# A change to a kernel

A Trainium2 kernel in raw Bass. Each change is traced through the code before it is run; then its result is given, and at the end why.

## The inputs

From the reference program:

~~~python
D_MODEL = 1024
BATCH = 1
SEQ = 256
DEPTH = 2
N_EVEN = (DEPTH + 1) // 2
N_ODD = DEPTH // 2
A_WIDTH = D_MODEL // 2
A_GROUP = 128
A_GROUPS = A_WIDTH // A_GROUP
A_CHUNK = 128
LN_EPS = 1e-5
B_WIDTH = D_MODEL // 2
B_HEAD = 64
B_HEADS = B_WIDTH // B_HEAD
LORA_W = 64
LORA_A = 64
LORA_G = 128
GN_EPS = 64e-5
SHIFT_W = 3 * B_WIDTH + LORA_W + LORA_A + LORA_G
EVEN_IN = 2 * A_WIDTH + SHIFT_W
C_HEAD = 64
C_HEADS = D_MODEL // C_HEAD
C_PATTERNS = ((128, 1), (512, 4), (2048, 16))
Q_BLOCK = 128
NEG_INF = -1e30
D_FF = 2816
CONV_WIDTH = 3
RMS_EPS = 1e-6
N_EVEN_2 = (DEPTH + 1) // 2
N_ODD_2 = DEPTH // 2
N_SUB = 3
FFN_RES = 0.5
D_FF_2 = ((8 * D_MODEL // 3 + 127) // 128) * 128
POOL_WINDOWS = (2, 4, 8, 16)
POOL_GROUPS = len(POOL_WINDOWS)
POOL_DIM = D_MODEL // 2
POOL_GROUP_DIM = POOL_DIM // POOL_GROUPS
D_SSM = D_MODEL
SSD_HEADDIM = 64
SSD_HEADS = D_SSM // SSD_HEADDIM
SSD_GROUPS = 2
D_STATE = 128
CONV_K = 4
CONV_DIM = D_SSM + 2 * SSD_GROUPS * D_STATE
def setup_inputs(seed=0):
    out = dict(first_inputs(seed))
    for name, value in second_inputs(seed + 1).items():
        if name != "x":
            out[name + "_2"] = value
    for name, value in third_inputs(seed + 2).items():
        if name != "x":
            out[name + "_3"] = value
    return out
def setup_inputs(seed=0):
    import zlib
    import numpy as np
    out = dict(_drawn_inputs(seed))
    spreads = {}
    factors = {'ev_ln_g': 5.213,
     'ev_ln_b': 4.75,
     'ev_b_s': 3.521,
     'ev_w2': 6.523,
     'ev_a0': 2.914,
     'ev_k_k': 8.0,
     'ev_k_a': 6.025,
     'ev_gn_g': 6.441,
     'ev_gn_b': 5.47,
     'od_norm': 8.0,
     'pool_scale_2': 5.388,
     'ssd_conv_b_2': 6.823,
     'ssd_d_2': 6.97,
     'ssd_norm_g_2': 3.486,
     'mla_q_norm_g_2': 8.0,
     'mla_kv_norm_g_2': 7.605,
     'gla_out_norm_3': 3.205,
     'conv_b_3': 4.033}
    for name, (base, spread) in spreads.items():
        noise = np.random.default_rng([zlib.crc32(name.encode()), seed]).standard_normal(out[name].shape)
        drawn = base * np.exp(spread * noise) if base else spread * noise
        out[name] = jnp.asarray(drawn.astype(out[name].dtype))
    for name, factor in factors.items():
        out[name] = (out[name] * factor).astype(out[name].dtype)
    return out
~~~

## The kernel

This version passes the check below. Parts that the changes do not touch are left out, as marked.

~~~python
from contextlib import ExitStack
import numpy as np
import concourse.bass as bass
from concourse import mybir
F32 = mybir.dt.float32
F32R = mybir.dt.float32r
I32 = mybir.dt.int32
ALU = mybir.AluOpType
ACT = mybir.ActivationFunctionType
P = 128
T = 256
NCH = T // P
D = 1024
KD = D // P
# ... lines 15 to 50 left out
CONSTS = [("ident", 128), ("eps", 4), ("tri", 256), ("ones", 128), ("blk64", 128)]
# ... lines 52 to 59 left out
def shape_constants():
# ... lines 61 to 64 left out
    c[:, CCOL["ident"]:CCOL["ident"] + P] = np.eye(P)
    c[:, CCOL["ones"]:CCOL["ones"] + P] = 1
    c[:, CCOL["blk64"]:CCOL["blk64"] + P] = (s // 64) == (t // 64)
    for e, j in EPS_COL.items():
        c[:, CCOL["eps"] + j] = e
    out = {"const": c}
# ... lines 71 to 77 stand in the diff
    many = ((d >= 0) & (d <= 128)).astype(int) + ((d >= 0) & (d % 4 == 0)) + ((d >= 0) & (d % 16 == 0))
    bias = np.where(many > 0, np.log(np.maximum(many, 1)) * 8.0, -1e30)
    out["dil"] = np.concatenate([bias[:P, :P], bias[P:]], 1)
    bias = np.where(d >= 0, 0.0, -1e30)
# ... lines 82 to 87 left out
    out["mla"] = np.concatenate([bias[:P, :P], bias[P:], rot, invf[:, None]], 1)
    cnt = np.stack([1.0 / np.minimum(np.arange(T) + 1, w) for w in (2, 4, 8, 16)]).reshape(1, -1)
    sel = np.zeros((P, 16, P))
    sel[np.arange(16), np.arange(16)] = 1
    out["ssd"] = np.concatenate([np.tile(cnt, (P, 1)), sel.reshape(P, -1)], 1)
# ... lines 93 to 100 left out
    out["gla"] = np.concatenate([hot, middle], 1)
    return {k: np.ascontiguousarray(v, np.float32) for k, v in out.items()}
class Steps:
# ... lines 104 to 110 left out
    def at(self, name):
        return self.known[name] if self.known is not None else 1
def three_blocks(nc, dram, out, counts):
    S = Steps(counts)
    stack = ExitStack()
    with stack:
        def sb(name, shape, dt=F32):
            return stack.enter_context(nc.sbuf_tensor(name, shape, dt))
        def sem(name):
            return stack.enter_context(nc.semaphore(name))
        ring = sb("ring", [P, SLOTS, UNIT])
        w_hi = sb("w_hi", [P, SLOTS, UNIT], F32R)
        w_lo = sb("w_lo", [P, SLOTS, UNIT], F32R)
        x = sb("x", [P, KD, T])
        hf = sb("hf", [P, KD, T])
        root = sb("root", [P, 3])
        rtok = sb("rtok", [P, 2])
        twice_w = sb("twice_w", [P, 2, KD, 2])
        twice_g = sb("twice_g", [P, 2, KD])
        twice_root = sb("twice_root", [P, 4])
        twice_rtok = sb("twice_rtok", [P, 4])
        rms = sb("rms", [P, T])
        once = rms
        rstd = sb("rstd", [P, T])
        vec = sb("vec", [P, NVEC])
        const = sb("const", [P, NCONST])
        mod = sb("mod", [P, 144])
        modg = sb("modg", [P, 48])
        modr = sb("modr", [P, 48])
        mixed_size = 21504
        below = sb("below_mix", [P, 768])
# ... lines 142 to 167 left out
        mix = sb("mix", [P, mixed_size])
        h_hi = sb("h_hi", [P, KD, T], F32R)
        h_lo = sb("h_lo", [P, KD, T], F32R)
        ps = [stack.enter_context(nc.psum_tensor(f"ps{i}", [P, 512], F32)) for i in range(8)]
# ... lines 172 to 183 left out
        def after(name):
            return steps[name.split(":")[0]], S.at(name)
        def step(name):
            S.mark(name)
            return steps[name.split(":")[0]], 1
# ... lines 189 to 198 left out
        def carve(off, *shape):
            n = int(np.prod(shape))
            assert off + n <= mixed_size, (off, shape)
            v = mix[:, off:off + n]
            if len(shape) == 1:
                return v
            names = "abcde"[:len(shape)]
            return v.rearrange(f"p ({' '.join(names)}) -> p {' '.join(names)}", **dict(zip(names[1:], shape[1:])))
        ones, ident, blk64, tri = C("ones"), C("ident"), C("blk64"), C("tri", 256)
        eps_at = {e: const[:, CCOL["eps"] + j:CCOL["eps"] + j + 1] for e, j in EPS_COL.items()}
        order = [n for n, _, _ in STREAM]
        kind = {n: k for n, k, _ in STREAM}
        count = {n: c for n, _, c in STREAM}
# ... lines 212 to 224 left out
        def lo(dve, n, i=0):
            if not isinstance(i, int) or n < UNITS:
                dve.wait_ge(hi_ready, n + 1 + i * 3)
                dve.tensor_tensor(w_lo[:, n % SLOTS], ring[:, n % SLOTS], w_hi[:, n % SLOTS],
                                  ALU.subtract).then_inc(lo_ready[n % SLOTS], 1)
        def first_hi(act, half):
            cols = slice(half * UNIT // 2, (half + 1) * UNIT // 2)
            act.wait_ge(*((load_sem("w0"), 16) if half == 0 else (w_full[0], 16)))
            done = act.activation(w_hi[:, 0, cols], ring[:, 0, cols], ACT.Copy)
            done.then_inc(*(step("act:ev.whi") if half == 0 else (hi_ready, 1)))
        def first_lo(eng, half):
            cols = slice(half * UNIT // 2, (half + 1) * UNIT // 2)
            eng.wait_ge(*(after("act:ev.whi") if half == 0 else (hi_ready, 1)))
            done = eng.tensor_tensor(w_lo[:, 0, cols], ring[:, 0, cols], w_hi[:, 0, cols], ALU.subtract)
            done.then_inc(*(step("dve:ev.wlo") if half == 0 else (lo_ready[0], 1)))
        def unit_by_kind(pe, n):
            def block(kind, k):
                act, w = (h_lo if kind == "lo" else h_hi)[:, k], w_lo if kind == "w_lo" else w_hi
                for b in range(2):
                    c = (2 * k + b) * P
                    done = pe.matmul(ps[n][:, b * T:(b + 1) * T], w[:, n, c:c + P], act, start=kind == "hi" and b == 0 and k == 0,
                                     stop=kind == "w_lo" and b == 1 and k == KD - 1, skip_group_check=True)
# ... lines 247 to 264 left out
        def lo_half(dve, n, half):
            cols = slice(half * UNIT // 2, (half + 1) * UNIT // 2)
            if half == 0:
                dve.wait_ge(hi_ready, n + 1)
            done = dve.tensor_tensor(w_lo[:, n % SLOTS, cols], ring[:, n % SLOTS, cols], w_hi[:, n % SLOTS, cols],
                                     ALU.subtract)
            if half == 1:
# ... lines 272 to 276 left out
        def a_unit(pe, n, bank, i=0, blocks=2, ks=KD, parts=None, mid=None):
            pe.wait_ge(lo_ready[n % SLOTS], n // SLOTS + 1 + i)
            s = n % SLOTS
            if parts:
                for k in range(ks):
                    pe.wait_ge(*after(f"act:{parts}.hi{k}"))
                    for b in range(2):
                        c, o = (2 * k + b) * P, ps[bank][:, b * T:(b + 1) * T]
                        pe.matmul(o, w_hi[:, s, c:c + P], h_hi[:, k], start=b == 0 and k == 0, stop=False,
                                  skip_group_check=True)
                        pe.matmul(o, w_lo[:, s, c:c + P], h_hi[:, k], start=False, stop=False, skip_group_check=True)
                for k in range(ks):
                    if k % 2 == 0:
                        pe.wait_ge(*after(f"dve:{parts}.lo{k // 2}"))
                    for b in range(2):
                        c, o = (2 * k + b) * P, ps[bank][:, b * T:(b + 1) * T]
                        done = pe.matmul(o, w_hi[:, s, c:c + P], h_lo[:, k], start=False, stop=b == 1 and k == ks - 1,
                                         skip_group_check=True)
# ... lines 295 to 302 left out
        def a_unit_by_token(pe, n, bank):
            pe.wait_ge(lo_ready[n % SLOTS], n // SLOTS + 1)
            s = n % SLOTS
            for c in range(NCH):
                o = ps[bank][:, c * T:(c + 1) * T]
                for k in range(KD):
                    t = slice(c * P, (c + 1) * P)
# ... lines 310 to 316 left out
        def b_unit(pe, n, i, a_hi, a_lo, first, last, tag=None, far=False, banks=(2, 3, 4, 5), mid=None):
# ... lines 318 to 323 left out
            for kk, b in tiles:
# ... lines 325 to 327 left out
                done = product(pe, down_block(b, far, banks), (w_hi[:, s, c:c + P], w_lo[:, s, c:c + P]), a_hi(kk), a_lo(kk),
                               first and kk == 0 and (b % 2 == 0 or far and b == 7), last and kk == 1 and b % 2 == 1,
                               skip_group_check=True)
# ... lines 331 to 342 left out
        def norm_act_squares(act, tag, src, kb, eps, ready, dst=0):
            for q, (k, n) in enumerate(square_tiles(tag, kb)):
                for w in ready(q):
                    act.wait_ge(*w)
                act.activation(hf[:, dst + k:dst + k + n], src[:, k:k + n], ACT.Square).then_inc(*step(f"act:{tag}.sq{q}"))
# ... lines 348 to 374 left out
        def norm_pool(pool, tag):
            if tag in TWICE:
                return
            for q in range(3):
                pool.wait_ge(*after(f"act:{tag}.sq{q}"))
                pool.tensor_tensor(hf[:, 2 * q], hf[:, 2 * q], hf[:, 2 * q + 1],
                                   ALU.add).then_inc(*step(f"pool:{tag}.pair{q}"))
        def keep_warm(pe, n, bank=1, tag=None):
# ... lines 383 to 472 left out
        def norm_dve_parts(dve, tag, src, kb, gain, shift=None, dst=0, split=True, to=None):
# ... lines 474 to 479 left out
            for q in range(kb // 2 if split else 0):
# ... lines 481 to 484 left out
                else:
                    for j in range(2):
                        done = dve.scalar_tensor_tensor(out=h_lo[:, k + j], in0=hf[:, k + j], scalar=shift(k + j),
                                                        in1=h_hi[:, k + j], op0=ALU.add, op1=ALU.subtract)
                done.then_inc(*step(f"dve:{tag}.lo{q}"))
        DOWN_BANKS = {"dil": (2, 3, 0, 1), "mla": (2, 3, 0, 1)}
        def residual_dve(dve, tag, last_unit, factor=None, between=None):
            if tag in TWICE:
                dve.wait_ge(*after(f"dve:{tag}.re7"))
            for q, (k, n) in enumerate(square_tiles(tag, KD)):
                if q == 1 and between is not None:
# ... lines 496 to 499 left out
                for b in range(k, k + n):
                    o = down_block(b, far, banks)
                    if factor is None and n == 1:
                        done = dve.tensor_tensor(x[:, b], o, x[:, b], ALU.add)
                    elif factor is not None:
                        done = dve.scalar_tensor_tensor(out=x[:, b], in0=o, scalar=factor(b), in1=x[:, b],
                                                        op0=ALU.mult, op1=ALU.add)
                if factor is None and n == 2:
# ... lines 508 to 510 left out
            if between is not None:
# ... lines 512 to 592 left out
        m_sum = sb("m_sum", [P, 4])
# ... lines 594 to 646 left out
        def ffn_act(act, name):
            f = int(name[3:])
            conv = name in conv_ffns
            def up(m, n, i):
                e = m % 2
                act.wait_ge(unit_done, n + 1 + i * 3)
                if conv:
# ... lines 654 to 657 left out
                    for half in range(2):
                        done = act.activation(acc[:, e, half], ps[e][:, half * T:(half + 1) * T], ACT.Identity,
                                              scale=vat("fcw" + name[3:], 88 + 22 * half + m + i * 2),
                                              bias=vat("fcb" + name[3:], 22 * half + m + i * 2))
# ... lines 662 to 682 left out
        def ffn_dve(dve, name):
            f = int(name[3:])
            conv = name in conv_ffns
            def up(m, n, i):
                e = m % 2
                if conv:
# ... lines 689 to 691 left out
                    for half in range(2):
                        dve.scalar_tensor_tensor(out=acc[:, e, half, 1:T], in0=zs[:, e, half, 0:T - 1],
                                                 scalar=vat("fcw" + name[3:], 44 + 22 * half + m + i * 2),
                                                 in1=acc[:, e, half, 1:T], op0=ALU.mult,
                                                 op1=ALU.add).then_inc(taps_done, 1)
                    for half in range(2):
                        dve.wait_ge(taps_done, k + half + 1 + i * 8)
                        dve.scalar_tensor_tensor(out=acc[:, e, half, 2:T], in0=zs[:, e, half, 0:T - 2],
                                                 scalar=vat("fcw" + name[3:], 22 * half + m + i * 2),
                                                 in1=acc[:, e, half, 2:T], op0=ALU.mult,
# ... lines 702 to 713 left out
                if name in dve_alone:
                    dve.wait_ge(ghi_done, 22 * f + m + 1 + i * 2)
                    dst, src = (g_lo[:, m], g_hi[:, m]) if isinstance(i, int) else (g_lo[:, m + 2 * i], g_hi[:, m + 2 * i])
                    dve.tensor_tensor(dst, gf[:, e], src, ALU.subtract).then_inc(glo_done, 1)
# ... lines 718 to 734 left out
        def ffn_pool(pool, name):
            f = int(name[3:])
            def up(m, n, i):
                pool.wait_ge(ghi_done, 22 * f + m + 1 + i * 2)
                dst, src = (g_lo[:, m], g_hi[:, m]) if isinstance(i, int) else (g_lo[:, m + 2 * i], g_hi[:, m + 2 * i])
                pool.tensor_tensor(dst, gf[:, m % 2], src, ALU.subtract).then_inc(glo_done, 1)
# ... lines 741 to 748 left out
        EB, EW = 5632, 9216
# ... lines 750 to 754 left out
        ev_xc = carve(EW, 4, T)
        ev_sq = carve(EW + 1024, 4, T)
        ev_vtok = carve(EW + 2048, NCH, 512)
        ev_ws = carve(EW + 3072, 4, P)
        ev_ya = carve(EW + 6656, 4, T)
        ev_w2a2 = carve(EW + 4608, 512)
        ev_g2 = carve(EW + 5120, 512)
        ev_rows = carve(EW + 5632, 2, 512)
        ev_sg = carve(EW + 6656, NCH, 512)
        ev_a = carve(EW + 9728, 4, T)
        ev_kk = carve(EW + 10752, 4, T)
# ... lines 766 to 768 left out
        ev_ar = carve(EW, 4, NCH, 2, P)
        ev_be = carve(EW + 2048, 4, NCH, P)
        ev_ka = carve(EW + 3072, 4, NCH, P)
        ev_v = carve(EW + 4096, NCH, 512)
# ... lines 773 to 781 stand in the diff
        ev_z = carve(EW + 11776, 4, 64)
        hroot = sb("hroot", [P, 2, NCH * 8])
# ... lines 784 to 793 stand in the diff
        def bank(i, *shape):
            names = "abcde"[:len(shape)]
            return ps[i][:, 0:int(np.prod(shape))].rearrange(
                f"p ({' '.join(names)}) -> p {' '.join(names)}", **dict(zip(names[1:], shape[1:])))
        def by_block(ap, nb):
            return ap.unsqueeze(1).broadcast_to([P, nb, ap.shape[-1]])
        def by_token(ap, n):
            return ap.unsqueeze(len(ap.shape)).broadcast_to([*ap.shape, n])
        def ev_act_loads(act):
            s = load_sem("ev")
            act.dma_start(ev_lc[:], dram["c_ev"]).then_inc(s, 16)
# ... lines 805 to 808 left out
            act.dma_start(gb_hot[0:33], dram["c_gla"][0:33, 0:384]).then_inc(load_sem("rel"), 16)
            act.dma_start(gb_rel[0:32], dram["rel_bias"]).then_inc(load_sem("rel"), 16)
            act.dma_start(gb_rel[32:33], dram["const"][0:1, CCOL["ones"]:CCOL["ones"] + 8]).then_inc(load_sem("rel"), 16)
            act.dma_start(ev_rows[0:1], dram["ev_rows"].rearrange("(a p) n -> a p n", a=1)).then_inc(s, 16)
# ... lines 813 to 827 stand in the diff
            unit_by_kind(pe, 0)
            unit_by_kind(pe, 1)
            pe.wait_ge(const_in, 16)
            for l in range(2, EV_UNITS):
# ... lines 832 to 842 left out
                    pe.wait_ge(load_sem("ev"), 96)
# ... lines 844 to 865 left out
                if l == 10:
# ... lines 867 to 875 left out
                    for c in range(NCH):
                        for k in range(4):
                            done = pe.transpose(bank(3 + c, 4, P)[:, k], ev_xc[:, k, c * P:(c + 1) * P], ident)
# ... lines 879 to 882 left out
        def ev_pe(pe):
# ... lines 884 to 891 left out
            for b in range(4):
                done = pe.matmul(bank(2 if b < 2 else 7, 2, T)[:, b % 2], blk64, hf[:, 4 + b], start=True, stop=True)
# ... lines 894 to 907 left out
            for c in range(NCH):
                for b in range(4):
                    done = pe.transpose(bank(c, 4, P)[:, b], pm[:, 8 + b, c * P:(c + 1) * P], ident)
# ... lines 911 to 913 left out
            for j, src in enumerate((ev_be, ev_ka)):
                for b in range(4):
                    done = pe.transpose(bank((5, 2)[j], 4, P)[:, b], src[:, b, 0], ident)
# ... lines 917 to 919 left out
            for m in range(16):
                c, h = m // 8, m % 8
                r = slice(64 * (h % 2), 64 * (h % 2) + 64)
                if m >= 2:
                    pe.wait_ge(*after(f"dve:ev.m4_{m - 2}"))
                o = bank(6 + m % 2, 4, P)
                ar = ev_ar[r, h // 2, c]
                pe.matmul(o[:, 0:2], ev_ka[r, h // 2, c], ar, start=True, stop=True)
                done = pe.matmul(o[:, 2:4], ev_be[r, h // 2, c], ar, start=True, stop=True)
                done.then_inc(*step(f"pe:ev.m4_{m}"))
            pe.wait_ge(*after("act:ev.v"))
# ... lines 931 to 941 stand in the diff
                done = pe.matmul(ps[6][:, 64 * h:64 * h + 64], ev_m4[0][:, h, 1], ev_v[:, 0, 64 * h:64 * h + 64],
                                 start=h == 0, stop=h == 7, skip_group_check=True)
            done.then_inc(*step("pe:ev.r0"))
            for h in range(0, 8, 2):
                pe.matmul(bank(7, 4, 64)[:, h // 2], ev_m4[1][:, h, 1], ev_v[:, 1, 64 * h:64 * h + 64], start=h == 0, stop=False,
                          skip_group_check=True)
            pe.wait_ge(*after("act:ev.bk"))
# ... lines 949 to 962 stand in the diff
                ev_pe_update(pe, l, 3)
            for g in range(4):
                pe.wait_ge(*after(f"dve:ev.xx6_{g}"))
            pe.wait_ge(*after("dve:ev.r0"))
            ev_pe_solve(pe, 0)
            pe.wait_ge(*after("dve:ev.yalo"))
            for h in range(8):
                pe.matmul(bank(1, 4, 64)[ev_rows_of(h), h // 2], ev_bk[:, 1, 64 * h:64 * h + 64], ev_v[:, 0, 64 * h:64 * h + 64],
                          start=h < 2, stop=False, skip_group_check=True)
            for h in range(1, 8, 2):
                pe.matmul(bank(6, 4, 64)[:, h // 2], ev_m4[1][:, h, 1], ev_v[:, 1, 64 * h:64 * h + 64], start=h == 1, stop=False,
                          skip_group_check=True)
            ev_out_part(pe, 0, 0, 2)
            pe.wait_ge(*after("dve:ev.u0"))
            for h in range(8):
                done = pe.matmul(bank(1, 4, 64)[ev_rows_of(h), h // 2], ev_bk[:, 0, 64 * h:64 * h + 64], ev_u[:, h],
                                 start=False, stop=h > 5, skip_group_check=True)
# ... lines 980 to 983 left out
            for h in range(8):
                r = ev_rows_of(h)
                done = pe.matmul(bank(7 - h % 2, 4, 64)[:, h // 2], ev_ar[r, h // 2, 1, 1], ev_z[r, h // 2], start=False,
                                 stop=h > 5, skip_group_check=True)
# ... lines 988 to 994 left out
            for h in range(8):
                r = ev_rows_of(h)
                pe.matmul(bank(7, 4, P)[r, h // 2], ev_z[r, h // 2], ev_ar[r, h // 2, 1, 0], start=h < 2, stop=False,
                          skip_group_check=True)
# ... lines 999 to 1012 left out
            head_over(pe, "ev.o", 6)
            ev_out_part(pe, 1, 10, 16)
        def ev_rows_of(h):
# ... lines 1016 to 1023 stand in the diff
                pe.matmul(bank(at, 4, P)[ev_rows_of(h), h // 2], ev_v[:, c, 64 * h:64 * h + 64], ev_m4[c][:, h, 0],
                          start=first and h < 2, stop=False, skip_group_check=True)
        def ev_pe_corrections(pe, c, at):
            for h in range(8):
                done = pe.matmul(bank(at, 4, P)[ev_rows_of(h), h // 2], ev_u[:, h], ev_m4[c][:, h, 2], start=False, stop=h > 5,
                                 skip_group_check=True)
            done.then_inc(*step(f"pe:ev.o{c}"))
        def ev_out_part(pe, l, first, end):
# ... lines 1032 to 1035 left out
            for kk, b in [(i // 8, i % 8) for i in range(first, end)]:
                c = (8 * kk + b) * P
                done = product(pe, down_block(b, False), (w_hi[:, s, c:c + P], w_lo[:, s, c:c + P]), h_hi[:, 2 * l + kk],
                               h_lo[:, 2 * l + kk], l == 0 and kk == 0 and b % 2 == 0, False, skip_group_check=True)
            if end == 16:
                done.then_inc(unit_done, 1)
        def head_sums(pe, tag, sums):
            for b in range(4):
                for c in range(NCH):
                    done = pe.matmul(sums[:, 8 * c + 2 * b:8 * c + 2 * b + 2], hf[:, b, c * P:(c + 1) * P],
                                     blk64[:, 0:P:64], start=True, stop=True)
            done.then_inc(*step(f"pe:{tag}ss"))
        def head_over(pe, tag, first):
            pe.wait_ge(*after(f"dve:{tag}rs"))
            for h in range(8):
                for c in range(NCH):
                    done = pe.matmul(bank(first + h // 4, 2, T)[64 * (h % 2):64 * (h % 2) + 64, h // 2 % 2, c * P:(c + 1) * P],
                                     hroot[:, 1, 8 * c + h:8 * c + h + 1].broadcast_to([P, 64]), ident,
                                     start=True, stop=True)
            done.then_inc(*step(f"pe:{tag}over"))
# ... lines 1056 to 1074 stand in the diff
            for l in range(EV_UNITS):
                n = BASE["ev_in"] + l
                act.wait_ge(unit_done, n + 1)
                act.activation(mix[:, 512 * l:512 * l + 512], ps[l % 3][:], ACT.Copy).then_inc(z_free, 1)
# ... lines 1079 to 1094 left out
                if l == 6:
                    act.wait_ge(*after("dve:ev.kk0"))
                    act.wait_ge(unit_done, BASE["ev_in"] + 1)
                    act.activation(hf[:, 0:4], ev_kk, ACT.Square).then_inc(*step("act:ev.kksq"))
# ... lines 1099 to 1125 left out
        def ev_act(act):
# ... lines 1127 to 1138 left out
            done.then_inc(*step("act:ev.v"))
            act.wait_ge(*after("dve:ev.ya"))
            act.activation(h_hi[:, 0:4], ev_ya, ACT.Copy).then_inc(*step("act:ev.yahi"))
            act.wait_ge(*after("pe:ev.bk"))
# ... lines 1143 to 1148 stand in the diff
                    act.wait_ge(*after(f"pe:ev.y{n}"))
                    if l == 0 and g == 0:
                        act.wait_ge(*after("pe:ev.bonus"))
# ... lines 1152 to 1160 stand in the diff
            act.wait_ge(*after("pe:ev.oss"))
            act.activation(hroot[:, 0], ps[0][:, 0:16], ACT.Sqrt, scale=1.0 / 64,
                           bias=eps_at[64e-5]).then_inc(*step("act:ev.oroot"))
            for j in range(2):
# ... lines 1165 to 1167 left out
        def ev_dve_early(dve):
            raw, pm = ev_raw, ev_pm
            for l in range(EV_UNITS):
                lo(dve, BASE["ev_in"] + l + SLOTS)
                if l == 2:
                    dve.wait_ge(*after("pe:ev.mean"))
                    dve.scalar_tensor_tensor(out=ev_xc, in0=by_block(ps[6][:, 0:T], 4), scalar=-1.0 / 512, in1=raw[:, 0:4],
# ... lines 1175 to 1180 left out
                if l == 5:
# ... lines 1182 to 1188 left out
                    dve.tensor_tensor(ev_xc, ev_xc, by_block(rstd[:], 4), ALU.mult).then_inc(*step("dve:ev.v1"))
# ... lines 1190 to 1194 left out
                if l == 7:
                    dve.wait_ge(*after("act:ev.a"))
                    for b in range(4):
                        done = dve.tensor_scalar(hf[:, 4 + b], ev_a[:, b], V("ev_k_a", b), omka[:, b:b + 1], ALU.mult, ALU.add)
                    done.then_inc(*step("dve:ev.ka1"))
                    dve.wait_ge(*after("dve:ev.ka1"))
                    dve.tensor_tensor(pm[:, 4:8], pm[:, 4:8], hf[:, 4:8], ALU.mult).then_inc(*step("dve:ev.k"))
                if l == 8:
# ... lines 1203 to 1206 left out
                    for b in range(4):
                        done = dve.scalar_tensor_tensor(out=hf[:, 4 + b], in0=pm[:, b], scalar=V("ev_r_k", b),
# ... lines 1209 to 1212 left out
                if l == 10:
# ... lines 1214 to 1222 left out
                    dve.tensor_tensor(ev_ar[:, :, :, 0], r4, ev_e1[:, :, :, 0], ALU.mult)
                    dve.tensor_tensor(ev_ar[:, :, :, 1], ev_kk.rearrange("p b (c t) -> p b c t", c=2), ev_e1[:, :, :, 1],
                                      ALU.mult).then_inc(*step("dve:ev.ar"))
# ... lines 1226 to 1228 left out
        def ev_dve(dve):
            raw, pm = ev_raw, ev_pm
            dve.wait_ge(z_free, zbase["ev_in"] + EV_UNITS)
            dve.wait_ge(*after("dve:ev.ar"))
# ... lines 1233 to 1240 left out
            dve.tensor_tensor(ev_be, ev_a.rearrange("p b (c t) -> p b c t", c=2), ev_e2, ALU.mult)
            k4 = pm[:, 4:8].rearrange("p b (c t) -> p b c t", c=2)
            dve.tensor_tensor(ev_ka, k4, ev_e2, ALU.mult).then_inc(*step("dve:ev.ka"))
            for c in range(NCH):
                t = slice(c * P, (c + 1) * P)
# ... lines 1246 to 1248 left out
            dve.tensor_tensor(h_lo[:, 0:4], ev_ya, h_hi[:, 0:4], ALU.subtract).then_inc(*step("dve:ev.yalo"))
            for m in range(16):
                dve.wait_ge(*after(f"pe:ev.m4_{m}"))
                if m == 0:
                    dve.wait_ge(*after("dve:ev.yalo"))
                if m == 8:
                    dve.wait_ge(*after("pe:ev.v"))
                    dve.wait_ge(*after("dve:ev.bonus"))
                dve.tensor_tensor(ev_m4[m // 8][:, m % 8].rearrange("p (f e) t -> p f e t", f=2),
# ... lines 1258 to 1283 stand in the diff
                    dve.wait_ge(*after("pe:ev.r0"))
                    dve.tensor_copy(ev_r.rearrange("p h v -> p (h v)"), ps[6][:]).then_inc(*step("dve:ev.r0"))
                if l == 3:
                    for b in range(4):
# ... lines 1288 to 1293 left out
            for e in range(2):
                done = dve.tensor_copy(ev_r[:, e:8:2], bank(7 - e, 4, 64))
# ... lines 1296 to 1309 left out
            for j in range(2):
                s = slice(2 * j, 2 * j + 2)
# ... lines 1312 to 1321 left out
            for j in range(2):
                dve.wait_ge(*after(f"act:ev.ybhi{j}"))
                dve.tensor_tensor(h_lo[:, 4 + 2 * j:6 + 2 * j], ev_yb[:, 2 * j:2 * j + 2], h_hi[:, 4 + 2 * j:6 + 2 * j],
                                  ALU.subtract).then_inc(*step(f"dve:ev.yblo{j}"))
# ... lines 1326 to 1382 left out
        def att_pe_step(pe, a, k):
            t, n = a["tag"], a["heads"] // 2
            if k < n:
                if k >= 1 + a["deep"]:
                    pe.wait_ge(*after(f"dve:{t}.max{k - 1 - a['deep']}"))
                pair = (2 * k, 2 * k + 1)
                terms = [a["terms"](h) for h in pair]
                last = len(terms[0]) - 1
                for j in range(last + 1):
                    for c in range(NCH):
                        for e, h in enumerate(pair):
                            q, key = terms[e][j]
                            done = pe.matmul(scores_of(a, h)[c], q[:, c * P:(c + 1) * P], key[:, 0:(c + 1) * P],
                                             start=j == 0 and c == 0, stop=j == last, skip_group_check=True)
# ... lines 1397 to 1410 left out
            if 0 <= m < n:
# ... lines 1412 to 1414 left out
                for e in range(2):
                    for j in range(3):
                        done = pe.transpose(ps[4 + e][:, j * P:(j + 1) * P],
                                            a["s"][:, (2 * m + e) % 6, j * P:(j + 1) * P], ident)
# ... lines 1419 to 1449 left out
        def att_dve_step(dve, a, k, between=None):
# ... lines 1451 to 1467 left out
            if 0 <= m < n:
                pair = slice(2 * m, 2 * m + 2)
                dve.wait_ge(*after(f"act:{t}.e{m}"))
                dve.reciprocal(a["st"][:, 3, pair], a["st"][:, 2, pair]).then_inc(*step(f"dve:{t}.r{m}"))
# ... lines 1472 to 1478 left out
            if m >= 0 and m % 2 == 1:
                j = m // 2
                dve.wait_ge(*after(f"act:{t}.hi{j}"))
                dve.tensor_tensor(a["to"][1][:, 2 * j:2 * j + 2], bank(6 + j % 2, 2, T), a["to"][0][:, 2 * j:2 * j + 2],
                                  ALU.subtract).then_inc(*step(f"dve:{t}.lo{j}"))
# ... lines 1484 to 1505 left out
        def dil_pe(pe):
# ... lines 1507 to 1514 left out
            for l, (what, _) in enumerate(DIL_ORDER):
# ... lines 1516 to 1651 left out
        def mla_act(act):
# ... lines 1653 to 1655 left out
            def squares(tag, j, dst):
                act.wait_ge(z_free, z + (1 if tag == "mla.kv" else 2 + j))
                src = ml_kv_in if tag == "mla.kv" else ml_q_in[:, 2 * j:2 * j + 2]
                act.activation(hf[:, dst:dst + 2], src, ACT.Square).then_inc(*step(f"act:{tag}.sq{j}"))
            def halves():
                for k in range(2):
                    act.wait_ge(*after(f"dve:mla.kv.h{k}"))
                    act.activation(e_hi[:, k], hf[:, 6 + k], ACT.Copy).then_inc(*step(f"act:mla.kv.hi{k}"))
# ... lines 1664 to 1711 left out
        def mla_dve(dve):
# ... lines 1713 to 1722 left out
            dve.tensor_tensor(e_lo[:, 0:2], hf[:, 6:8], e_hi[:, 0:2], ALU.subtract).then_inc(*step("dve:mla.kv.lo0"))
# ... lines 1724 to 1731 left out
            dve.tensor_scalar(ml_turn, ml_turn, MAGIC, None, ALU.subtract).then_inc(*step("dve:mla.t1"))
# ... lines 1733 to 1792 left out
        def ssd_pool(pool):
# ... lines 1794 to 1808 left out
            pool.tensor_tensor(sd_pd, sd_pd, sd_u, ALU.subtract).then_inc(*step("pool:ssd.d"))
            for j in range(3):
                s = slice(2 * j, 2 * j + 2)
                pool.wait_ge(*after(f"dve:ssd.yz{j}"))
                pool.tensor_tensor(hf[:, s], sd_y[:, s], sd_y[:, s], ALU.mult).then_inc(*step(f"pool:ssd.gsq{j}"))
                if j == 1:
                    pool.wait_ge(*after("pool:ssd.gsq1"))
                    pool.tensor_tensor(hf[:, 0:2], hf[:, 0:2], hf[:, 2:4], ALU.add).then_inc(*step("pool:ssd.gs0"))
                if j == 2:
                    pool.wait_ge(*after("pool:ssd.gsq2"))
                    pool.tensor_tensor(hf[:, 4], hf[:, 4], hf[:, 5], ALU.add).then_inc(*step("pool:ssd.gs1"))
        SD_Y_BANK = (6, 7, 6, 7)
        def ssd_pe(pe):
# ... lines 1822 to 1931 left out
            for c in range(NCH):
                pe.matmul(sums[:, 2 * c + 1:2 * c + 2], hf[:, 4, c * P:(c + 1) * P], ones[:, 0:1], start=False, stop=False,
                          skip_group_check=True)
# ... lines 1935 to 1956 left out
        def ssd_act(act):
# ... lines 1958 to 2026 left out
            act.activation(hf[:, 6:8], sd_y[:, 6:8], ACT.Square).then_inc(*step("act:ssd.gsq3"))
# ... lines 2028 to 2037 left out
        def ssd_dve(dve):
# ... lines 2039 to 2125 left out
            def low(j):
# ... lines 2127 to 2129 left out
                dve.tensor_tensor(lo_, hf[:, 2 * j:2 * j + 2], hi_, ALU.subtract).then_inc(*step(f"dve:ssd.ylo{j}"))
# ... lines 2131 to 2162 left out
        def gla_pool(pool):
            for h in range(4):
                pool.wait_ge(*after(f"act:gla.gsq{h}"))
                pool.tensor_tensor(hf[:, 2 * h], hf[:, 2 * h], hf[:, 2 * h + 1], ALU.add).then_inc(*step(f"pool:gla.gpair{h}"))
# ... lines 2167 to 2256 left out
        def gla_act(act):
# ... lines 2258 to 2294 left out
            def squares():
                act.activation(root[:, 2:3], eps_at[1e-6], ACT.Sqrt)
                for h in range(4):
                    act.wait_ge(*after(f"pe:gla.o{h}"))
                    act.activation(hf[:, 2 * h:2 * h + 2], bank(2 + h, 2, T), ACT.Square).then_inc(*step(f"act:gla.gsq{h}"))
# ... lines 2300 to 2332 left out
        def gla_dve(dve):
# ... lines 2334 to 2374 left out
            def low():
                for h in range(4):
                    s = slice(2 * h, 2 * h + 2)
                    dve.wait_ge(*after(f"act:gla.ghi{h}"))
                    dve.tensor_tensor(p_lo[:, s], gl_r[:, s], p_hi[:, s], ALU.subtract).then_inc(*step(f"dve:gla.glo{h}"))
# ... lines 2380 to 2397 left out
            def last_low(q):
                s, p = slice(2 * q, 2 * q + 2), (2 * q + 4) % KD
                dve.wait_ge(*after(f"act:gla.mhi{q}"))
                dve.tensor_tensor(h_lo[:, p:p + 2], gl_mixed[:, s], h_hi[:, p:p + 2], ALU.subtract).then_inc(*step(f"dve:gla.mlo{q}"))
# ... lines 2402 to 2415 left out
        with nc.Block() as block:
            @block.sync
            def _(sp):
# ... lines 2419 to 2472 left out
                for q in range(4):
                    sp.wait_ge(*after(f"dve:{last}.h{2 * q + 1}"))
                    sp.dma_start(out[:, 2 * q * T:(2 * q + 2) * T],
                                 hf[:, 2 * q:2 * q + 2].rearrange("p k t -> p (k t)")).then_inc(stored, 16)
                sp.wait_ge(stored, 64)
            @block.tensor
            def _(pe):
# ... lines 2480 to 2488 left out
            def _(act):
# ... lines 2490 to 2508 left out
            def _(dve):
# ... lines 2510 to 2531 left out
            def _(pool):
# ... lines 2533 to 2569 left out
    at = {}
# ... lines 2571 to 2615 left out
    for name, _, n in STREAM:
# ... lines 2617 to 2666 left out
    for _ in range(2):
# ... lines 2668 to 2675 left out
~~~

## The check

Each version is built for the chip and then run in the instruction-level simulator with its race detector on. The run must end, and the outputs must be finite and agree with the reference within bounds. A version can fail by a data race, a semaphore race, a deadlock, NaN or inf, wrong values, a read of memory that it has not written, or a refusal by the build. The simulator fills memory that was never written with NaN and refuses most reads of bytes that still belong to an earlier tile.

## Change 1, to the kernel above

~~~diff
--- before.py
+++ after.py
@@ -71,7 +71,9 @@
     lev = np.stack([((s // (1 << l)) % 2 == 0) & (s // (2 << l) == t // (2 << l)) & ((t // (1 << l)) % 2 == 1)
                     for l in range(7)], 1)
     pair = lev[:, 0].T
-    out["ev"] = np.concatenate([pair, lev[:, 1:].reshape(P, -1), lev[:, 0]], 1)
+    def diagonal(m):
+        return np.concatenate([m[:64, ..., :64], m[64:, ..., 64:]], 0)
+    out["ev"] = np.concatenate([diagonal(pair), diagonal(lev[:, 1:6]).reshape(P, -1), diagonal(lev[:, 0]), diagonal(np.eye(P))], 1)
     out["ev_mid"] = np.concatenate([s <= t, s < t], 1).astype(int) - (s <= 63)
     tt, kk = np.arange(T)[:, None], np.arange(T)[None, :]
     d = tt - kk
@@ -773,9 +775,10 @@
         ev_bk = carve(EW + 5120, 2, 512)
         ev_bonus = carve(EW + 10752, 4, T)
         ev_m4 = [carve(EW + 6656, 8, 4, P), carve(5120, 8, 4, P)]
-        ev_xx = carve(1024, 16, 2, P)
-        ev_mt = [carve(EW + 6144, 4, P), carve(EW + 11776, 4, P)]
-        ev_y = hf[:].rearrange("p a b -> p (a b)").rearrange("p (m t) -> p m t", m=16)
+        ev_xq, ev_xo, ev_ltc = carve(1024, 16, 2, 64), carve(3072, 16, 64), carve(4096, 16, 64)
+        ev_mt = [carve(EW + 6144, 4, 64), carve(EW + 11776, 4, 64)]
+        ev_y = hf[:, 0:4].rearrange("p a b -> p (a b)").rearrange("p (m t) -> p m t", m=16)
+        halves = [slice(0, 64), slice(64, P)]
         ev_r = carve(EW + 2048, 8, 64)
         ev_u = carve(EW + 2560, 8, 64)
         ev_o = carve(EW + 3072, 4, T)
@@ -784,10 +787,10 @@
         ev_f = sb("ev_f", [P, 4])[:]
         ev_oc = carve(1024, 4, T)
         ev_yb = carve(3072, 4, T)
-        ev_lc = sb("ev_lc", [P, 128 + 768 + 128])
+        ev_lc = sb("ev_lc", [P, 512])
         ev_mid = carve(EW + 7680, 2 * P)
-        ev_pairT = ev_lc[:, 896:1024]
-        ev_pair, ev_lev = ev_lc[:, 0:128], ev_lc[:, 128:896].rearrange("p (l t) -> p l t", l=6)
+        ev_pair, ev_pairT, ev_ident = ev_lc[:, 0:64], ev_lc[:, 384:448], ev_lc[:, 448:512]
+        ev_lev = ev_lc[:, 64:384].rearrange("p (l t) -> p l t", l=5)
         tri2 = tri.rearrange("p (e t) -> p e t", e=2)
         omka = sb("omka", [P, 4])
         omu = sb("omu", [P, 14])
@@ -813,15 +816,14 @@
         def ev_pool(pool):
             pool.wait_ge(load_sem("ev"), 96)
             pool.tensor_tensor(ev_ws, ev_ws, by_block(tri[:, 0:P], 4), ALU.mult).then_inc(*step("pool:ev.ws"))
-            for l in range(6):
+            for l in range(5):
                 for g in range(4):
                     n = 4 * l + g
                     if l == 0:
-                        pool.wait_ge(*after(f"dve:ev.m4_{8 * (g // 2) + 7}"))
+                        pool.wait_ge(*after(f"act:ev.lt{g}"))
                     if n >= 2:
                         pool.wait_ge(*after(f"pe:ev.y{n - 2}"))
-                    lt = ev_m4[g // 2][:, g % 2:8:2, 3]
-                    pool.tensor_tensor(ev_mt[g % 2], lt, by_block(ev_lev[:, l], 4),
+                    pool.tensor_tensor(ev_mt[g % 2], ev_ltc[:, 4 * g:4 * g + 4], by_block(ev_lev[:, l], 4),
                                        ALU.mult).then_inc(*step(f"pool:ev.mt{n}"))
         def ev_pe_early(pe):
             raw, pm = ev_raw, ev_pm
@@ -931,11 +933,15 @@
             pe.wait_ge(*after("act:ev.bk"))
             pe.wait_ge(*after("dve:ev.ya"))
             for g in range(4):
+                if g >= 2:
+                    pe.wait_ge(*after(f"act:ev.lt{g - 2}"))
                 for q in range(4):
                     c, h = g // 2, 2 * q + g % 2
-                    r = slice(64 * (h % 2), 64 * (h % 2) + 64)
-                    done = pe.matmul(bank(g, 4, P)[:, q], ev_ar[r, h // 2, c, 1], ev_be[r, h // 2, c],
-                                     start=True, stop=True)
+                    r = halves[h % 2]
+                    for e in halves:
+                        ar, be = ev_ar[r, h // 2, c, 1, e], ev_be[r, h // 2, c, e]
+                        pe.matmul(bank(g, 8, 64)[e, q], ar, be, start=True, stop=True)
+                        done = pe.matmul(bank(4 + g % 2, 8, 64)[e, q], be, ar, start=True, stop=True)
                 done.then_inc(*step(f"pe:ev.l{g}"))
             pe.wait_ge(*after("dve:ev.m4_15"))
             for h in range(8):
@@ -949,14 +955,19 @@
             for l in range(6):
                 for g in range(4):
                     n = 4 * l + g
-                    pe.wait_ge(*after(f"pool:ev.mt{n}"))
+                    if l < 5:
+                        pe.wait_ge(*after(f"pool:ev.mt{n}"))
                     pe.wait_ge(*after(f"dve:ev.xx{l}_{g}"))
                     if n >= 2:
                         pe.wait_ge(*after(f"act:ev.y{n - 2}"))
-                    w = P if l < 5 else 64
                     for q in range(4):
-                        done = pe.matmul(bank(n % 2, 4, P)[:, q, 0:w], ev_mt[g % 2][:, q], ev_xx[:, 4 * g + q, 0, 0:w],
-                                         start=True, stop=True)
+                        m, o = 4 * g + q, bank(n % 2, 8, 64)
+                        if l == 5:
+                            done = pe.matmul(o[64:P, q], ev_m4[g // 2][0:64, g % 2 + 2 * q, 3, 64:P], ev_xq[0:64, m, 0],
+                                             start=True, stop=True)
+                            continue
+                        for e in halves:
+                            done = pe.matmul(o[e, q], ev_mt[g % 2][e, q], ev_xq[e, m, 0], start=True, stop=True)
                     done.then_inc(*step(f"pe:ev.y{n}"))
                     if g > 0:
                         ev_pe_update(pe, l, g - 1)
@@ -1016,8 +1027,10 @@
             return slice(64 * (h % 2), 64 * (h % 2) + 64)
         def ev_pe_solve(pe, c):
             for h in range(8):
-                done = pe.matmul(ps[c][:, 64 * h:64 * h + 64], ev_xx[:, 8 * c + 4 * (h % 2) + h // 2, 1], ev_r[:, h],
-                                 start=True, stop=True)
+                m, o = 8 * c + 4 * (h % 2) + h // 2, ps[c][:, 64 * h:64 * h + 64]
+                for e in halves:
+                    pe.matmul(o[e], ev_xq[e, m, 1], ev_r[e, h], start=True, stop=e is halves[0], skip_group_check=True)
+                done = pe.matmul(o[64:P], ev_xo[0:64, m], ev_r[0:64, h], start=False, stop=True, skip_group_check=True)
             done.then_inc(*step(f"pe:ev.u{c}"))
         def ev_pe_values(pe, c, at, first):
             for h in range(8):
@@ -1056,19 +1069,18 @@
         def ev_pe_update(pe, l, g):
             pe.wait_ge(*after(f"act:ev.y{4 * l + g}"))
             n = 4 * l + g
-            if n == 1:
-                pe.wait_ge(*after("dve:ev.xx0_3"))
-            for half in range(2):
-                if n >= 2:
-                    pe.wait_ge(*after(f"dve:ev.xx{(n - 2) // 4 + 1}_{(n - 2) % 4}"))
-                o = bank(4 - 2 * (n % 2) + half, 2, 2, P)
-                for q in range(2):
-                    m = 4 * g + 2 * half + q
-                    if l == 5:
-                        done = pe.matmul(o[0:64, q, 1, 64:P], ev_y[:, m, 0:64], ev_xx[:, m, 1, 64:P], start=True, stop=True)
-                        continue
-                    pe.matmul(o[:, q, 0], ev_xx[:, m, 1], ev_y[:, m], start=True, stop=True)
-                    done = pe.matmul(o[:, q, 1], ev_y[:, m], ev_xx[:, m, 1], start=True, stop=True)
+            if n < 2:
+                pe.wait_ge(*after(f"act:ev.lt{n + 2}"))
+            o = bank((4, 5, 2, 3)[g], 4, 2, 64)
+            for q in range(4):
+                m = 4 * g + q
+                if l == 5:
+                    done = pe.matmul(o[0:64, q, 1], ev_y[64:P, m], ev_xq[64:P, m, 1], start=True, stop=True)
+                    continue
+                for e in halves:
+                    pe.matmul(o[e, q, 0], ev_xq[e, m, 1], ev_y[e, m], start=True, stop=True)
+                for e in halves:
+                    done = pe.matmul(o[e, q, 1], ev_y[e, m], ev_xq[e, m, 1], start=True, stop=True)
             done.then_inc(*step(f"pe:ev.xx{l}_{g}"))
         def ev_act_early(act):
             raw, pm = ev_raw, ev_pm
@@ -1143,6 +1155,9 @@
             for j in range(2):
                 done = act.activation(ev_bk[:, j], ps[(5, 2)[j]][:], ACT.Copy)
             done.then_inc(*step("act:ev.bk"))
+            for g in range(4):
+                act.wait_ge(*after(f"pe:ev.l{g}"))
+                act.activation(ev_ltc[:, 4 * g:4 * g + 4], bank(4 + g % 2, 8, 64)[:, 0:4], ACT.Copy).then_inc(*step(f"act:ev.lt{g}"))
             for l in range(6):
                 for g in range(4):
                     n = 4 * l + g
@@ -1152,9 +1167,8 @@
                         act.wait_ge(*after("dve:ev.kk"))
                     if l > 0:
                         act.wait_ge(*after(f"pe:ev.xx{l - 1}_{g}"))
-                    w = P if l < 5 else 64
-                    act.activation(ev_y[:, 4 * g:4 * g + 4, 0:w], bank(n % 2, 4, P)[:, :, 0:w],
-                                   ACT.Copy).then_inc(*step(f"act:ev.y{n}"))
+                    r = slice(0 if l < 5 else 64, P)
+                    act.activation(ev_y[r, 4 * g:4 * g + 4], bank(n % 2, 8, 64)[r, 0:4], ACT.Copy).then_inc(*step(f"act:ev.y{n}"))
             act.activation(root[:, 2:3], eps_at[1e-6], ACT.Sqrt)
             act.wait_ge(*after("dve:ev.oc"))
             act.activation(hf[:, 0:4], ev_oc, ACT.Square).then_inc(*step("act:ev.osq"))
@@ -1258,26 +1272,25 @@
                                   bank(6 + m % 2, 2, 2, P), tri2.unsqueeze(1).broadcast_to([P, 2, 2, P]), ALU.mult).then_inc(*step(f"dve:ev.m4_{m}"))
             for g in range(4):
                 dve.wait_ge(*after(f"pe:ev.l{g}"))
-                xg = ev_xx[:, 4 * g:4 * g + 4]
-                lt = ev_m4[g // 2][:, g % 2:8:2, 3]
-                dve.wait_ge(*after(f"dve:ev.m4_{8 * (g // 2) + 7}"))
+                xg = ev_xq[:, 4 * g:4 * g + 4]
+                dve.wait_ge(*after(f"act:ev.lt{g}"))
                 if g == 0:
                     dve.wait_ge(*after("act:ev.f"))
-                dve.tensor_tensor(xg[:, :, 0], bank(g, 4, P), by_block(ev_pair, 4), ALU.mult)
-                dve.tensor_tensor(xg[:, :, 1], lt, by_block(ev_pairT, 4), ALU.mult).then_inc(*step(f"dve:ev.x{g}"))
+                dve.tensor_tensor(xg[:, :, 0], bank(g, 8, 64)[:, 0:4], by_block(ev_pair, 4), ALU.mult)
+                dve.tensor_tensor(xg[:, :, 1], ev_ltc[:, 4 * g:4 * g + 4], by_block(ev_pairT, 4),
+                                  ALU.mult).then_inc(*step(f"dve:ev.x{g}"))
                 dve.wait_ge(*after(f"dve:ev.x{g}"))
                 for e in range(2):
-                    done = dve.tensor_tensor(xg[:, :, e], by_block(ident, 4), xg[:, :, e], ALU.subtract)
+                    done = dve.tensor_tensor(xg[:, :, e], by_block(ev_ident, 4), xg[:, :, e], ALU.subtract)
                 done.then_inc(*step(f"dve:ev.xx0_{g}"))
             for l in range(6):
                 for g in range(4):
                     dve.wait_ge(*after(f"pe:ev.xx{l}_{g}"))
-                    n = 4 * l + g
-                    for half in range(2):
-                        v = ev_xx[:, 4 * g + 2 * half:4 * g + 2 * half + 2]
-                        o = bank(4 - 2 * (n % 2) + half, 2, 2, P)
-                        if l == 5:
-                            v, o = v[0:64, :, 1, 64:P], o[0:64, :, 1, 64:P]
+                    o = bank((4, 5, 2, 3)[g], 4, 2, 64)
+                    if l == 5:
+                        done = dve.tensor_scalar(ev_xo[0:64, 4 * g:4 * g + 4], o[0:64, :, 1], -1.0, None, ALU.mult)
+                    else:
+                        v = ev_xq[:, 4 * g:4 * g + 4]
                         done = dve.tensor_tensor(v, v, o, ALU.subtract)
                     done.then_inc(*step(f"dve:ev.xx{l + 1}_{g}"))
                 if l == 2:
~~~

### Trace

1. Hunks in order.
 - `shape_constants`: `out["ev"]` becomes pair, five levels, pairT and identity, each folded to 64 columns.
 - Carves: `ev_xx` (1024..5120) becomes `ev_xq` 1024..3072, `ev_xo` 3072..4096 and `ev_ltc` 4096..5120. `ev_mt` halves, `ev_y` takes `hf[:, 0:4]`, and `halves` is added.
 - `ev_lc` shrinks to 512 columns with new views.
 - `ev_pool`: five levels, reading `ev_ltc` after `act:ev.lt`.
 - `ev_pe`, L products: 64x64 blocks into banks g and 4+g%2.
 - `ev_pe`, level loop: half blocks, with l=5 special.
 - `ev_pe_solve`: two diagonal products plus one off-diagonal product.
 - `ev_pe_update`: one bank per g, (4,5,2,3).
 - `ev_act`: the `ev.lt` copies and the `ev.y` half rows.
 - `ev_dve`: start values, updates, and `ev_xo` at l=5.

2. Constants. `lev` is [128,7,128]. `diagonal(lev[:, 1:6])` is [128,5,64], 320 columns, so the total is 64+320+64+64 = 512. Views 0:64, 64:384, 384:448 and 448:512 match that order. Level l merges blocks of 2^l, so levels 0..5 stay inside a 64 half; level 6 is the only cross-half one, replaced by l=5 of the loop. The width of `dram["c_ev"]` is declared in left-out lines.

3. Is the algebra still an inverse? Write M = [[A,0],[B,C]].
 - The slice `ev_m4[...][0:64, g % 2 + 2 * q, 3, 64:P]` is strictly above the diagonal of L^T, so it is B^T.
 - The l=5 product is B·A^-1, landing on partitions 64:128 of bank n%2. ACT copies rows 64:P into `ev_y`.
 - The update is `matmul(o[0:64, q, 1], ev_y[64:P, m], ev_xq[64:P, m, 1])` = Y^T·C^-T = (C^-1·B·A^-1)^T.
 - DVE multiplies by -1.0 into `ev_xo[0:64]`, which is the lhsT needed to give rows 64:128 from `ev_r[0:64]`.
 - Indices: m = 4g+q with h = 2q+g%2 and c = g//2. The solve uses 8c+4(h%2)+h//2; for c=1, h=5 it gives 14, and g=3, q=2 gives 14. Signs and indices agree.

4. Start values. `bank(g, 8, 64)[e, q]` holds ar^T·be = L, masked by pair. `bank(4 + g % 2, ...)` holds be^T·ar = L^T, copied unmasked to `ev_ltc`; the level masks and pairT select strictly upper entries, so losing the triangular mask changes nothing. Both halves e are written for q=0..3 before ACT reads `[:, 0:4]`, so no unwritten word is read.

5. PSUM banks around the L products.
 - g=0 writes banks 0,4; g=1 writes 1,5; g=2 writes 2,4 after `act:ev.lt0`; g=3 writes 3,5 after `act:ev.lt1`. Banks 2 and 5 were read by `act:ev.bk`, which is waited for.
 - Is bank 4 free that early? Before, it was first rewritten after `act:ev.y0`. Its visible earlier use is the transpose into `bank(3 + c, 4, P)`. `dve:ev.ya` and `act:ev.bk` come later in their queues. Other uses of bank 4 are in left-out lines; nothing printed remains pending.

6. PSUM banks in the level loop.
 - y0 writes bank 0 after `dve:ev.xx0_0`, after DVE read it; y1 likewise on bank 1. y2 waits for `act:ev.y0`.
 - Update n=0 writes bank 4 after `act:ev.lt2`, and n=1 bank 5 after `act:ev.lt3`: the last reads. Update g=2 writes bank 2 after y2's wait on `dve:ev.xx0_2`; g=3 likewise.
 - A middle trip, l=3, g=1: y13 waits for `dve:ev.xx3_1`, which also marks DVE's last read of bank 5. The update then waits for `act:ev.y13`.
 - Last trip: y23 into bank 1 waits for `act:ev.y21`; the update waits for `act:ev.y23`. The solve into ps[0] follows update 22, which waited for `act:ev.y22`. The `dve:ev.xx6_{g}` waits precede reuse of banks 2..5.

7. SBUF reuse.
 - `ev_xq[4g..]` is rewritten by DVE after `pe:ev.xx{l}_{g}`, later in PE order than the y products reading it.
 - ACT rewrites `ev_y` after `pe:ev.xx{l-1}_{g}`. `ev_mt[g%2]` is rewritten after `pe:ev.y{n-2}`.
 - `ev_mt[0]` lies over the old `ev_rows` area. The removed Pool wait was `dve:ev.m4_7`; `act:ev.lt0` implies `pe:ev.l0`, behind `m4_15` products that waited for `dve:ev.m4_13`. That is stronger.
 - `ev_ltc` covers raw blocks 16..19 and ACT now writes it. `act:ev.lt0` follows `dve:ev.ya`, past the early DVE work, and ACT's queue is strict FIFO by the Trainium skill's TensorE page. Readers in left-out lines cannot be listed, but this place was already overwritten in this phase.
 - `ev_yb` at 3072 overlays `ev_xo` as it overlaid `ev_xx`; its inputs need the chunk 1 solve.

8. Deadlock? PE l2 needs `act:ev.lt0`, which needs only l0. ACT reaches the lt copies after `act:ev.bk`, before any y. DVE needs `pe:ev.l` and `act:ev.lt`. Pool runs 20 products and PE waits for mt only when l<5. No cycle among these.

9. The solve's flags. For e=0, start and stop are True. For e=1, start is True and stop False; the third product has start=False, stop=True. The PSUM page puts the cleared region at the bank times the quadrants written, so rows 0:64 and 64:128 are separate and nothing starts between e=1 and its addition. The sum is right.

10. Row tiles in the solve: e=1 uses rows 64:128 and the third product rows 0:64, both into partitions 64:128 of ps[c]. The PSUM page warns that two row tiles writing one bank and quadrant at once can collide. Does anything order them? Only TensorE queue order; no semaphore lies between. The TensorE page says matmuls start and end in program order, though tiles can overlap. This is a chip hazard; whether the simulator flags a pair on one queue is not shown. The level products use matching row and column halves, so they meet in no quadrant.

11. Legality. lhsT and rhs share start partitions 0 or 64, outputs start at 0 or 64, Pool touches SBUF only, and each DVE instruction has at most one PSUM input. `e is halves[0]` compares the same list object. SBUF shrinks.

12. Weighing: algebra, banks and waits close. The riskiest new access is the third solve product, ordered by the PE queue and correct by its start flags; a collision report there is possible, not certain. Early use of bank 4 is closed by the waits on `act:ev.bk` and `dve:ev.ya` as far as printed. The forecast is a pass.

Verdict before the run: it passes the check (chance of passing: 77 in 100).

### Result

The version failed with a data race.

~~~text
PsumBankConflict: PSUM bank conflict (core 0): PE WRITE(ps0) and the earlier PE WRITE(ps0) both use PSUM bank 0, partitions 64-95, and nothing orders them: the earlier instruction is PE instruction #1276 and engine PE is only synchronized with PE instructions through #1274. PSUM collision: two Tensor Engine matmuls from different row tiles (stationary operands at SBUF partitions 64 and 0, tiling mode 64x64) write the same PSUM bank quadrant (partitions 64-127 and 64-127) without ordering. The PE array runs different row tiles of one tiling mode concurrently; on trn2 this is NRT error 1004 (PSUM_COLLISION) at 4 or more fp32 columns per matmul and silently wrong sums at 1-2 columns.
Prior Instruction I-2065 :  PE Matmult out=[dt.float32@ps0_set+32768:[[512, 64], [1, 64]]] in=[dt.float32@mix_set+1387520:[[21504, 64], [1, 64]], dt.float32@mix_set+1377344:[[21504, 64], [1, 64]]] start_tensor_calc=True stop_tensor_calc=False tile_size=(64, 64) tile_position=(64, 64) 
Current Instruction I-2066 :  PE Matmult out=[dt.float32@ps0_set+32768:[[512, 64], [1, 64]]] in=[dt.float32@mix_set+11264:[[21504, 64], [1, 64]], dt.float32@mix_set+3072:[[21504, 64], [1, 64]]] start_tensor_calc=False stop_tensor_calc=True tile_size=(64, 64) tile_position=(0, 64) 
~~~

## Trying a fix

Step 10 found this: instructions #1275 and #1276, row tiles 64 and 0, both write partitions 64-127 of `ps0` inside `ev_pe_solve`. A repair can order them or make them one product; joining them in `ev_xo` also spares the next head's start flag.

~~~diff
--- before.py
+++ after.py
@@ -1029,7 +1029,6 @@
             for h in range(8):
                 m, o = 8 * c + 4 * (h % 2) + h // 2, ps[c][:, 64 * h:64 * h + 64]
-                for e in halves:
-                    pe.matmul(o[e], ev_xq[e, m, 1], ev_r[e, h], start=True, stop=e is halves[0], skip_group_check=True)
-                done = pe.matmul(o[64:P], ev_xo[0:64, m], ev_r[0:64, h], start=False, stop=True, skip_group_check=True)
+                pe.matmul(o[0:64], ev_xq[0:64, m, 1], ev_r[0:64, h], start=True, stop=True)
+                done = pe.matmul(o[64:P], ev_xo[:, m], ev_r[:, h], start=True, stop=True)
             done.then_inc(*step(f"pe:ev.u{c}"))
         def ev_pe_values(pe, c, at, first):
@@ -1289,4 +1288,5 @@
                     o = bank((4, 5, 2, 3)[g], 4, 2, 64)
                     if l == 5:
+                        dve.tensor_copy(ev_xo[64:P, 4 * g:4 * g + 4], ev_xq[64:P, 4 * g:4 * g + 4, 1])
                         done = dve.tensor_scalar(ev_xo[0:64, 4 * g:4 * g + 4], o[0:64, :, 1], -1.0, None, ALU.mult)
                     else:
~~~

One product over all 128 rows now fills partitions 64:128, and the other product fills only 0:64, so no quadrant has two row tiles. The copy follows `pe:ev.xx5_{g}`, behind DVE's last write of `ev_xq`, and precedes the increment `dve:ev.xx6_{g}` that PE awaits. The upper half of `ev_xo` lay inside the old `ev_xx`. A later fault hidden by this one is the main risk; a pass is likelier. Chance of passing: 82 in 100.

The patched version passed the check.

The pass confirms that joining the two products cures the fault; the patched version was not run on a chip. The split solve is kept, except that output rows 64:128 again come from a full-height product, at the price of four DVE copies. No printed place needs the same mend. The cause's "instructions #1275 and #1276" is wrong: the message calls the earlier one "PE instruction #1276", and #1274 is the last one synchronized. The phrase "spares the next head's start flag" is also wrong as worded: the next head's products still carry `start=True`. What goes is the second row tile, which in the failing version also let the third product of one head meet the e=1 product of the next in partitions 64:128 of the same bank.

## Why change 1 failed

The rule stands in the message and in the Trainium skill's PSUM page: different row tiles of one tiling mode may not write one bank and quadrant at once, and software must order them. Before the change each head had a single full-height product, so only one row tile wrote. A chip would be harmed: error 1004 was measured at 4 or more fp32 columns, and each product here has 64. The failing version on a chip: not run.

The trace in hindsight. Step 10 found the exact pair and the missing semaphore, then set it aside: "This is a chip hazard; whether the simulator flags a pair on one queue is not shown." The check runs with its race detector on, and the PSUM page leaves the synchronisation of row tiles to software, so the queue alone does not settle this case. Program order of starts and ends does not stop two tiles from overlapping, as the step itself admitted. Step 12's "ordered by the PE queue and correct by its start flags" and its forecast of a pass were therefore wrong.

Step 9 judged only the flags; its sum holds only if the two writes are ordered.

Step 10's last sentence is false for l = 5: there the y product takes rows 0:64 into partitions 64:128, and the update takes rows 64:128 into partitions 0:64. What keeps these apart from the level 4 writes to the same banks is the waits on `act:ev.y{n - 2}` and `dve:ev.xx5_{g}`, not matching halves.

Step 7 calls the removed Pool wait `dve:ev.m4_7`; that is the value for g below 2, and for g = 2 and 3 it was `dve:ev.m4_15`. For those groups "That is stronger" is false, since the products behind `pe:ev.l{g}` are shown to wait only for `dve:ev.m4_13`. Pool's L^T reads now come from `ev_ltc`, ordered by `act:ev.lt{g}`, so removing the wait still does no harm.

To carry over. When a matmul is split along its rows into several products, whether or not they accumulate, compare the start partitions of the stationary operands: two row tiles of one tiling mode writing one PSUM bank and quadrant need a completion wait or an explicit drain between them, and the TensorE queue is neither.
